# A change to a kernel

A Trainium2 kernel in Tile. Each change is traced through the code before it is run; then its result is given, and at the end why.

## The inputs

From the reference program:

~~~python
D_MODEL = 2048
BATCH = 1
SEQ = 256
DEPTH = 1
HEAD_DIM = 64
N_HEADS_TOTAL = D_MODEL // HEAD_DIM
N_HEADS_A = N_HEADS_TOTAL // 4
N_KV_A = N_HEADS_A // 4
N_HEADS_B = N_HEADS_TOTAL // 4
N_HEADS_C = N_HEADS_TOTAL // 2
BLOCK = 128
WINDOW_A = 128
DILATED_PAIRS = ((128, 1), (512, 4), (2048, 16))
N_BUCKETS = 32
T5_MAX_DIST = 2048
D_FF = 256 * (-(-(8 * D_MODEL // 3) // 256))
CONV_WIDTH = 3
EPS = 1e-6
NEG_INF = -1e30
A_Q = N_HEADS_A * HEAD_DIM
A_KV = N_KV_A * HEAD_DIM
B_W = N_HEADS_B * HEAD_DIM
C_W = N_HEADS_C * HEAD_DIM
IN_WIDTH = A_Q + 2 * A_KV + 3 * B_W + 3 * C_W
MIX_WIDTH = A_Q + B_W + C_W
DEPTH_2 = 2
GRID_W = 64
CTX_LEN = 256
N_MIXERS = 2
N_POOL_LAYERS = (DEPTH_2 + N_MIXERS - 1) // N_MIXERS
N_MLA_LAYERS = DEPTH_2 // N_MIXERS
POOL_WIDTH = D_MODEL
POOL_GROUPS = 4
POOL_GROUP_DIM = POOL_WIDTH // POOL_GROUPS
POOL_WINDOWS = (2, 4, 8, 16)
MLA_HEADS = 16
Q_LORA_RANK = 512
KV_LORA_RANK = 512
QK_NOPE_DIM = 128
QK_ROPE_DIM = 64
V_HEAD_DIM = 128
def setup_inputs(seed=0):
    out = dict(first_inputs(seed))
    for name, value in second_inputs(seed + 1).items():
        if name != "x":
            out[name + "_2"] = value
    return out
def setup_inputs(seed=0):
    import zlib
    import numpy as np
    out = dict(_drawn_inputs(seed))
    spreads = {}
    factors = {'a_q_gain': 6.169,
     'a_k_gain': 7.846,
     'a_sinks': 40.955,
     'c_q_gain': 4.794,
     'c_k_gain': 5.183,
     'mix_out_gain': 3.412,
     'ffn_norm': 4.783,
     'conv_b': 4.823,
     'ada_b_2': 35.284,
     'pool_b_grp_2': 64.0,
     'mla_q_norm_2': 34.713,
     'ctx_2': 2.82,
     'pre_norm_2': 5.004,
     'post_norm_2': 8.0,
     'pool_scale_2': 8.0,
     'mla_kv_norm_2': 8.0}
    for name, (base, spread) in spreads.items():
        noise = np.random.default_rng([zlib.crc32(name.encode()), seed]).standard_normal(out[name].shape)
        drawn = base * np.exp(spread * noise) if base else spread * noise
        out[name] = __import__('jax').numpy.asarray(drawn.astype(out[name].dtype))
    for name, factor in factors.items():
        out[name] = (out[name] * factor).astype(out[name].dtype)
    return out
~~~

## The kernel

This version passes the check below. Parts that the changes do not touch are left out, as marked.

~~~python
import math
from collections import deque
from contextlib import ExitStack
import numpy as np
import concourse.bass as bass
import concourse.tile as tile
from concourse import mybir
from concourse._compat import with_exitstack
F32 = mybir.dt.float32
F32R = mybir.dt.float32r
AF = mybir.ActivationFunctionType
ALU = mybir.AluOpType
AX = mybir.AxisListType
PSUM = bass.MemoryType.PSUM
P = 128
S = 256
D = 2048
KD = D // P
# ... lines 19 to 47 left out
class Weights:
    RAW, SPL = 5, 3
    LEAD, SLEAD = 4, 2
    def __init__(self, nc, pool, units):
        self.nc, self.pool, self.units = nc, pool, units
        self.raw, self.hi, self.lo = {}, {}, {}
# ... lines 54 to 56 left out
    def _load(self, u):
        key, src, ab, kind = self.units[u]
        t = self.pool.tile([P, 1024], F32, tag="wraw", name=f"wr{u}", bufs=self.RAW)
        n = ab[0] * ab[1]
        self.raw[u] = t
        if len(src.shape) == 4:
            dst = t[:, :n].rearrange("p (a h b) -> p a h b", a=src.shape[1], h=src.shape[2])
            for i in range(src.shape[1]):
                self.nc.sync.dma_start(dst[:, i], src[:, i])
        else:
            self.nc.sync.dma_start(t[:, :n].rearrange("p (a b) -> p a b", a=ab[0]), src)
    def _split(self, u):
        key, src, ab, kind = self.units[u]
# ... lines 70 to 74 left out
        raw = self.raw[u]
        self.nc.scalar.copy(hi[:, :n], raw[:, :n])
        self.nc.vector.tensor_sub(lo[:, :n], raw[:, :n], hi[:, :n].bitcast(F32))
        self.hi[u], self.lo[u] = hi, lo
    def load(self, n):
        while self.loaded < n:
            self._load(self.loaded)
            self.loaded += 1
    def split_to(self, n):
        while self.split < n:
# ... lines 85 to 91 left out
    def next(self, key):
        u = self.i
        k, src, ab, kind = self.units[u]
        assert k == key, (k, key)
        self.i += 1
        self._ahead(u)
        n = ab[0] * ab[1]
        def v(t):
            return t[:, :n].rearrange("p (a b) -> p a b", a=ab[0])
        if kind == "split":
            r = v(self.hi.pop(u)), v(self.lo.pop(u))
            self.raw.pop(u)
            return r
        return v(self.raw.pop(u))
class Pipe:
    def __init__(self, every=1):
        self.queue, self.active, self.done, self.every = deque(), [], False, every
    def run(self):
        t = 0
        while self.queue or self.active or not self.done:
            for it in self.active:
                f = it[0][it[1]]
                it[1] += 1
                if f is not None:
                    f()
            self.active = [it for it in self.active if it[1] < len(it[0])]
            if self.queue and t % self.every == 0:
                item = self.queue.popleft()
                self.active.append([item, 1])
                if item[0] is not None:
                    item[0]()
            t += 1
            yield
class Kernel:
    def __init__(self, ctx, tc, io, out):
        self.ctx, self.tc, self.nc, self.io, self.out = ctx, tc, tc.nc, io, out
        self.uid = 0
# ... lines 129 to 135 stand in the diff
        kw.setdefault("bufs", 1)
        return (stack or self.ctx).enter_context(self.tc.tile_pool(name=name, reuse_waits="tile", **kw))
    def name(self, s):
        self.uid += 1
        return f"{s}_{self.uid}"
    def bank(self, b):
        return self.psum.tile([P, 512], F32, tag=f"b{b}", name=self.name(f"b{b}"))
    def vec(self, name, i):
        o = VOFF[name] + i
        return self.cols[:, o : o + 1]
    def work(self, tag, shape, dt=F32, bufs=2):
        return self.wk.tile([P] + list(shape), dt, tag=tag, name=self.name(tag), bufs=bufs)
    def transpose(self, out, in_):
        self.nc.tensor.transpose(out, in_, self.ident)
    def rstd(self, r, n):
        g = self.nc.gpsimd
        g.tensor_scalar(r, r, 1.0 / n, EPS, op0=ALU.mult, op1=ALU.add)
        e = self.nhalf
        if len(r.shape) == 3:
            e = e[:, : r.shape[1] * r.shape[2]].rearrange("p (a b) -> p a b", a=r.shape[1])
        else:
            e = e[:, : r.shape[1]]
        g.tensor_tensor(r, r, e, op=ALU.pow)
    def later(self, gen):
        self.bg.append(gen)
        if self.lastly in self.bg:
            self.bg.remove(self.lastly)
            self.bg.append(self.lastly)
        return gen
    def steps(self, n=1):
        for _ in range(n):
            for g in list(self.bg):
                try:
                    next(g)
                except StopIteration:
                    self.bg.remove(g)
    def tick(self, n=1):
        while (self.W.peek() or ("",))[0] in ("ada", "adv"):
            self.ada_unit()
        self.steps(n)
    def finish(self, *gens):
        while any(g in self.bg for g in gens) if gens else self.bg:
            self.steps()
    def xs(self, bank, xh, xl, wh, wl, first, last):
        mm = self.nc.tensor.matmul
        mm(bank, xh, wh, start=first, stop=False)
        mm(bank, xh, wl, start=False, stop=False)
        mm(bank, xl, wh, start=False, stop=last)
    def to_T(self, src, kts, gain, dst, banks, shift=None, each=2, made=None):
        waiting = []
        for i in range(0, len(kts) + each, each):
            parts = []
            for j, kt in enumerate(kts[i : i + each]):
                pt = self.bank(banks[(i + j) % len(banks)])
                for tt in range(2):
                    self.transpose(pt[:, tt * P : tt * P + P], src(tt)[:, (i + j) * P : (i + j + 1) * P])
                parts.append((pt, kt))
# ... lines 193 to 198 left out
    def split_T(self, parts, kts, gain, dst, shift=None):
        nc = self.nc
        ts = []
        for ps, kt in zip(parts, kts):
            hi = dst(kt)[0]
            if shift is None:
                nc.scalar.activation(hi, ps[:, :S], AF.Copy, scale=gain(kt))
                continue
            t = self.work("tsh", [256], bufs=4)
            ts.append(t)
            if kt % 2:
                nc.scalar.activation(t, ps[:, :S], AF.Identity, scale=gain(kt), bias=shift(kt))
                nc.scalar.copy(hi, t)
            else:
                nc.scalar.activation(hi, ps[:, :S], AF.Identity, scale=gain(kt), bias=shift(kt))
        for i, (ps, kt) in enumerate(zip(parts, kts)):
            hi, lo = dst(kt)
            if shift is None:
                nc.vector.scalar_tensor_tensor(lo, ps[:, :S], gain(kt), hi.bitcast(F32), op0=ALU.mult, op1=ALU.subtract)
                continue
            if kt % 2 == 0:
                nc.vector.tensor_scalar(ts[i], ps[:, :S], gain(kt), shift(kt), op0=ALU.mult, op1=ALU.add)
            nc.vector.tensor_sub(lo, ts[i], hi.bitcast(F32))
    def setup(self):
        nc, io = self.nc, self.io
        self.cp = self.pool("const")
        self.psum = self.pool("psum", space=PSUM)
# ... lines 226 to 228 left out
        self.T = self.big.tile([P, KD, 2, 2, S], F32R, name="T")
        self.cst = cp.tile([P, NCST], F32, name="cst")
        nc.scalar.dma_start(self.cst[:, 0:128], io["cst"][:, 0:128])
# ... lines 232 to 235 left out
        fvec = io["fvec"].rearrange("(a p) c -> p a c", p=P)
# ... lines 237 to 245 left out
        self.cT = cp.tile([P, KD, 32], F32, name="cT")
# ... lines 247 to 252 left out
        xv = io["x"].rearrange("(t p) d -> p t d", p=P)
        self.W = Weights(nc, self.wp, _units(io))
        for c in range(4):
            sl = slice(c * 512, c * 512 + 512)
            nc.sync.dma_start(self.x0[:, :, sl], xv[:, :, sl])
            self.W.load(c + 1)
        nc.scalar.dma_start(fv[:, 1:], fvec[:, 1:])
        self.nsink = cp.tile([P, 8], F32, name="nsink")
        nc.gpsimd.dma_start(self.nsink, io["a_sinks"].partition_broadcast(P))
        self.tab = self.x0p.tile([33, 24], F32, name="tab")
        self.G = self.x0p.tile([33, 2, 384], F32, name="G")
        nc.gpsimd.dma_start(self.tab[:32, :], io["rel_bias_table"])
        nc.gpsimd.memset(self.tab[32:33, :], 1.0)
        nc.gpsimd.dma_start(self.G, io["onehot"].rearrange("r (g c) -> r g c", g=2))
        nc.gpsimd.dma_start(self.cst[:, 128:], io["cst"][:, 128:])
        for a, n in ((0, 1), (1, NVT - 1)):
            pt = self.bank(3 - a)
            for i in range(n):
                self.transpose(pt[:, i * P : (i + 1) * P], fv[:, a + i, :])
            nc.vector.tensor_copy(self.cols[:, a * P : (a + n) * P], pt[:, : n * P])
            yield
    def ada_unit(self):
        nc = self.nc
        key = self.W.peek()
        w = self.W.next(key)
        if key[0] == "adv":
            return self.ada_vector(key, w)
        _, l, cg, q = key
        if q == 0:
            self.ada_ps = self.bank(7)
        for j in range(4):
            nc.tensor.matmul(
                self.ada_ps[32 * j : 32 * j + 32, :256], self.cT[:, 4 * q + j, :], w[:, j, :], start=q == 0, stop=q == 3
            )
        if q == 3:
            self.later(self.ada_cols(l, cg, self.ada_ps))
    def ada_vector(self, key, w):
# ... lines 290 to 297 stand in the diff
            c = self.cT[:, k, v : v + 1]
            if k == 0:
                nc.vector.tensor_scalar(acc[:, v], w[:, 0, :], c, None, op0=ALU.mult)
# ... lines 301 to 326 stand in the diff
            )
    def ada_bias(self, l, cg, n, t, b=None):
        sl = slice(2 * cg, 2 * cg + 2 * n) if b is None else slice(2 * cg + b, 2 * cg + 2 * n, 2)
        o = VOFF["ada_b"] + 48 * l
        bias = self.cols[:, o : o + 48][:, sl]
        self.nc.vector.tensor_tensor(
            self.adaC[:, l, sl, :], t, bias.unsqueeze(2).to_broadcast([P, bias.shape[1], 2]), op=ALU.add
        )
        if b != 0:
            self.ada_ready.update((l, cg + i) for i in range(n))
    def ada_cols(self, l, cg, ps):
        nc = self.nc
        row = self.wka.tile([P, 256], F32, tag="adar", name=self.name("adar"), bufs=2)
        nc.scalar.copy(row, ps[:, :256])
        yield
        while self.b6_held:
            yield
        pt = self.bank(6)
        for b in range(2):
            self.transpose(pt[:, b * P : b * P + P], row[:, b * P : b * P + P])
        t = self.wka.tile([P, 2, 2], F32, tag="adat", name=self.name("adat"), bufs=2)
        nc.vector.tensor_reduce(
            t, pt[:, :256].rearrange("p (b q r) -> p b r q", b=2, q=4)[:, :, 0:2, :], axis=AX.X, op=ALU.add
        )
        self.ada_bias(l, cg, 1, t)
    def bias_tables(self):
        nc = self.nc
        scr = self.scr = self.tc.dram_tile([24, 384], F32, name="vrow")
        heads = ((0, 8), (8, 16))
        ps = [self.bank(4 + i) for i in range(2)]
        for i, (h0, n) in enumerate(heads):
            nc.tensor.matmul(ps[i][:n, :384], self.tab[:, h0 : h0 + n], self.G[:, i, :], start=True, stop=True)
        yield
        for i, (h0, n) in enumerate(heads):
            vr = self.x0p.tile([16, 384], F32, name=f"vr{i}")
            nc.vector.tensor_copy(vr[:n, :], ps[i][:n, :384])
            nc.gpsimd.dma_start(scr[h0 : h0 + n, :], vr[:n, :])
    def hankel(self, dst, h0, n):
        src = self.scr[h0 : h0 + n, :]
        ap = bass.AP(src.tensor, src.offset, [[1, P], [384, n], [1, 256]])
        self.nc.gpsimd.dma_start(dst, ap)
    def mixing(self):
        nc, io, W = self.nc, self.io, self.W
        mm = nc.tensor.matmul
        st = ExitStack()
        xv = io["x"].rearrange("(t p) d -> p t d", p=P)
# ... lines 373 to 377 left out
        def x0_T():
            yield from self.to_T(
                lambda tt: xt[:, tt, :], list(range(KD)), lambda k: self.vec("attn_norm", k),
# ... lines 381 to 395 left out
        def group(key, cols, ku, nku):
# ... lines 397 to 399 left out
            for u in range(nku):
                while u * ku + ku - 1 not in x_ready:
                    self.steps()
                wh, wl = W.next((key, u))
                for tt in range(2):
                    for i in range(ku):
                        k = u * ku + i
                        self.xs(
                            banks[tt][:, :cols],
                            self.T[:, k, 0, 0, tt * P : tt * P + P], self.T[:, k, 1, 0, tt * P : tt * P + P],
                            wh[:, i, :], wl[:, i, :], k == 0, k == KD - 1,
# ... lines 411 to 414 left out
        self.steps()
        W.split_to(1)
        self.steps()
        W.split_to(2)
        self.steps()
# ... lines 420 to 446 left out
        def chunk_T(banks, gain, scale, dst):
            qn = self.work("qn", [2, 512], bufs=1)
            ids, bk = banks
            if gain is not None:
                sq = self.work("sq", [2, 512], bufs=1)
                ss = self.work("qss", [2, 8])
# ... lines 453 to 487 left out
        def soft_items(nheads, kT_of, qT, v_of, H, y_of, y0, sink, after):
            sh = {}
            def item(h):
# ... lines 491 to 499 left out
                def s1():
                    if c == 0:
                        sh["den"] = self.work("den", [2, 4], bufs=3)
                        sh["nm"] = self.work("nm", [2, 4], bufs=3)
# ... lines 504 to 506 left out
                    nz = st_["nz"] = self.work("nz", [384], bufs=5)
# ... lines 508 to 514 left out
                def s2():
                    pr = st_["pr"] = self.work("pr", [384], bufs=4)
# ... lines 517 to 521 left out
                def s3():
                    if sink is not None:
                        t = st_["es"] = self.work("es", [2, 4])
# ... lines 525 to 533 left out
                def s5():
                    pT = st_["pT"] = self.work("pT", [384], bufs=3)
# ... lines 536 to 559 left out
        def stick_items(qT, kT, V, y, after):
            sh = {}
            def item(h):
# ... lines 563 to 569 left out
                def s1():
                    z = st_["z"] = self.work("nz", [384], bufs=5)
                    nc.vector.tensor_add(z, st_["s"][:, :384], self.maskB)
                    na = st_["na"] = self.work("pr", [384], bufs=4)
# ... lines 574 to 588 left out
                def s5():
                    a = st_["a"] = self.work("pT", [384], bufs=3)
# ... lines 591 to 612 left out
        def norm_mix(y, w, k0):
            n = w // P
            ss = self.work("mss", [2, 2], bufs=1)
            r = self.work("mr", [2])
# ... lines 617 to 627 left out
            for k in range(k0, k0 + n, 2):
# ... lines 629 to 642 left out
                items.append([None] * 4 + [s4, s5])
# ... lines 644 to 650 left out
        def queue_after(gens, items):
            while any(g in self.bg for g in gens):
# ... lines 653 to 676 left out
        def a_kv():
            ss = self.work("qss", [2, 8])
            sq = self.work("sq", [2, 512], bufs=1)
            kn = self.work("qn", [2, 2, 128], bufs=1)
# ... lines 681 to 688 left out
            for tt in range(2):
                for sw in range(2):
                    src, r = hd(bk[tt][:, :128]), ss[:, tt, :2]
                    if sw:
                        src, r = src[:, ::-1, :], r[:, ::-1]
                    nc.vector.tensor_tensor(
                        hd(kn[:, sw, tt, :]), src, r.unsqueeze(2).to_broadcast([P, 2, HD]), op=ALU.mult
# ... lines 696 to 706 left out
        def y_a():
            if not ya:
                assert 15 in ready
                ya.append(ap.tile([P, 2, 1024], F32, tag="yC", name="yA"))
# ... lines 711 to 717 left out
        for hf in range(2):
            banks = {}
            for n, (u, cg) in enumerate(WO_ORDER):
                ks = WO_K[2 * u : 2 * u + 2]
                while not set(ks) <= ready:
                    self.steps()
# ... lines 724 to 739 left out
                wh, wl = W.next(("wo", hf, u, cg))
                for tt in range(2):
                    for i, k in enumerate(ks):
# ... lines 743 to 747 left out
                        if hf == 0 and u < 6 and (tt, i) in (((0, 0), (1, 0)) if n < 4 else ((0, 0), (0, 1), (1, 0))):
                            self.steps()
# ... lines 750 to 761 left out
                    self.sumsq(self.XR[:, tt, c * 512 : c * 512 + 512], self.ssq[:, tt, c : c + 1])
            prev = parts[i : i + 2]
            yield
    def x1_T(self, hf, after):
        while after in self.bg:
            yield
        for c in (2 * hf, 2 * hf + 1):
            yield from self.to_T(
                lambda tt: self.XR[:, tt, c * 512 : c * 512 + 512], list(range(4 * c, 4 * c + 4)), lambda k: self.vec("ffn_norm", k),
                lambda k: (self.T[:, k, 0, 0, :], self.T[:, k, 1, 0, :]), [0, 1, 2, 3] if not hf else [2, 3, 4, 5], made=self.h_ready,
            )
    def sumsq(self, src, acc):
        self.nc.scalar.activation(self.junk, src, AF.Square, accum_out=acc)
    def mod_cols(self, l, v, name):
        g = self.cp.tile([P, KD], F32, name=name)
        o = VOFF["pre"] + KD * l
        self.nc.vector.scalar_tensor_tensor(
            g, self.adaC[:, l, 16:32, v], 1.0, self.cols[:, o : o + KD], op0=ALU.add, op1=ALU.mult
        )
        return g
    def ffn(self):
        nc, io, W = self.nc, self.io, self.W
        st = ExitStack()
        T = self.T
        fp = self.pool("ffn", st)
        wk = self.wk = self.pool("ffn_w", st)
        r_bc = fp.tile([P, S], F32, name="r_bc")
        o = VOFF["c"]
        nc.scalar.activation(self.cT[:, :, 0:2], self.cols[:, o : o + 32].rearrange("p (v k) -> p k v", v=2), AF.Silu)
        def row_scale():
            ss = fp.tile([P, 2], F32, name="ss1")
            while len(self.h_ready) < KD:
                yield
            yield
            nc.vector.tensor_reduce(ss, self.ssq, axis=AX.X, op=ALU.add)
            self.rstd(ss, D)
# ... lines 798 to 804 stand in the diff
        rs = self.later(row_scale())
        act = fp.tile([P, max(FFN_SEGS), 2, S], F32R, name="act")
# ... lines 807 to 813 stand in the diff
            for t, b in zip(ts, banks):
                nc.vector.tensor_add(t, t, b[:, 0:256])
            yield
            for t in ts:
                nc.gpsimd.tensor_tensor(t, t, r_bc, op=ALU.mult)
            yield
            for i, t in enumerate(ts):
                u = self.work("cu", [S], bufs=10)
                nc.scalar.activation(u, t, AF.Identity, scale=self.vec("conv_w", 176 + f + i), bias=self.vec("conv_b", f + i))
                us.append(u)
            yield
            for d in (1, 2):
                for i, (t, u) in enumerate(zip(ts, us)):
                    nc.vector.scalar_tensor_tensor(
                        u[:, d:], t[:, : S - d], self.vec("conv_w", 88 * (2 - d) + f + i), u[:, d:], op0=ALU.mult, op1=ALU.add
                    )
            yield
        def gate_step(banks, f, keep):
            us = []
            yield from conv(banks, f, us)
            for u in us:
                nc.scalar.activation(u, u, AF.Silu)
            keep.extend(us)
        def up_step(banks, f, keep, a):
            us = []
            yield from conv(banks, NFB + f, us)
            for i, u in enumerate(us):
                nc.vector.tensor_mul(u, u, keep[i])
            yield
            for i, u in enumerate(us):
                nc.scalar.copy(act[:, a + i, 0, :], u)
            yield
            for i, u in enumerate(us):
                nc.vector.tensor_sub(act[:, a + i, 1, :], u, act[:, a + i, 0, :].bitcast(F32))
        rot = [-1]
        def bank():
            rot[0] += 1
            return self.bank(rot[0] % 6)
        f0 = 0
        for si, n in enumerate(FFN_SEGS):
            last = si == len(FFN_SEGS) - 1
            if si == 1:
                self.later(self.ctx_norm(st))
            made = {}
            for a in range(0, n, 2):
                keep = []
                for half in range(2):
                    banks = [bank() for i in range(2)]
                    for u in range(4):
                        while 4 * u + 3 not in self.h_ready:
                            self.steps()
                        wh, wl = W.next(("up", f0 + a, half, u))
                        for i in range(2):
                            for kk in range(4):
# ... lines 868 to 872 left out
                                nc.tensor.matmul(
                                    banks[i][:, :256], wl[:, kk, i * P : i * P + P], T[:, k, 0, 0, :],
                                    start=False, stop=k == KD - 1, skip_group_check=True,
# ... lines 876 to 883 left out
            for hf in range(2):
                banks = {}
                for u in range(n // 2):
                    self.finish(made[u])
                    for cg in range(2):
# ... lines 889 to 891 left out
                        wh, wl = W.next(("down", si, hf, u, cg))
# ... lines 893 to 903 left out
        while any(o is not g for o in self.bg):
            self.steps()
        st.close()
    def ctx_norm(self, st):
# ... lines 908 to 910 left out
        nc.sync.dma_start(xc, self.io["ctx"].rearrange("(t p) d -> p t d", p=P))
# ... lines 912 to 925 left out
        while not all((0, i) in self.ada_ready for i in range(16)):
# ... lines 927 to 929 left out
        for k in range(KD):
            while self.b6_held:
                yield
            self.b6_held = True
# ... lines 934 to 941 left out
            self.b6_held = False
            yield
    def pooling(self):
        nc, io, W, T = self.nc, self.io, self.W, self.T
# ... lines 946 to 949 left out
        def products(banks, key, rhs, nk, sl=slice(0, 512), steps=1, ready=None):
            for u in range(nk // 4):
                while ready is not None and 4 * u + 3 not in ready:
                    self.steps()
                wh, wl = W.next(key + (u,))
# ... lines 955 to 962 left out
                self.tick(steps)
# ... lines 964 to 972 left out
        def lat_norm():
            while self.x2_done in self.bg:
# ... lines 975 to 988 left out
            yield from self.to_T(
                lambda tt: xn[:, tt, :], list(range(KD)), lambda k: self.g0[:, k : k + 1],
# ... lines 991 to 994 left out
        for half in range(2):
            products(first[half], ("pc", 0, half), h_of, KD, slice(256, 512), 2)
        products(first[0], ("pu", 0, 0), h_of, KD, slice(0, 256), 2, n_ready)
# ... lines 998 to 1004 left out
        zy = yp.tile([P, KD, 512], F32, tag="zy", name="zy")
# ... lines 1006 to 1010 left out
        def pool_step(banks, g, pT, i0):
            w = POOL_WINDOWS[g]
            left, right = w // 2, w - 1 - w // 2
            us, ps = [], []
            for bank in banks:
# ... lines 1016 to 1018 left out
                us.append(u)
            yield
            for u in us:
                src, n, o = u, S + w - 1, 8 - left
                step = 1
                while step < w:
                    n -= step
                    s = self.work("ps", [2, S + 16], bufs=2)
                    nc.vector.tensor_add(s[:, :, :n], src[:, :, o : o + n], src[:, :, o + step : o + step + n])
                    src, o = s, 0
# ... lines 1029 to 1032 left out
                p = self.work("pp", [2, S], bufs=2)
                nc.vector.scalar_tensor_tensor(p, s[:, :, :S], 1.0 / w, u[:, :, 8 : 8 + S], op0=ALU.mult, op1=ALU.subtract)
                ps.append(p.rearrange("p h t -> p (h t)"))
                yield
            for i, p in enumerate(ps):
                nc.scalar.copy(pT[:, i0 + i, 0, :], p)
            yield
            for i, p in enumerate(ps):
# ... lines 1041 to 1054 left out
        def to_out():
# ... lines 1056 to 1061 left out
            for f0 in range(0, KD, 2):
                while f0 + 1 not in z_ready:
# ... lines 1064 to 1072 left out
        for g in range(4):
            pT = pp.tile([P, 4, 2, 512], F32R, tag="pT", name=f"pT{g}")
            gens = []
            for half in range(2):
                if g == 0:
                    banks = first[half]
                    if half:
                        products(banks, ("pu", 0, half), h_of, KD, slice(0, 256))
                else:
                    banks = pair()
                    products(banks, ("pu", g, half), h_of, KD)
                gens.append(self.later(pool_step(banks, g, pT, 2 * half)))
            for half in range(2):
                banks = pair()
                products(banks, ("pg", g, half), h_of, KD)
                gens.append(self.later(gate_step(banks, 4 * g + 2 * half)))
# ... lines 1089 to 1091 left out
            for half in range(2):
                banks = [self.bank(4 + 2 * half + i) for i in range(2)] if g == 3 else pair()
                products(banks, ("pr", g, half), lambda k, h: pT[:, k, h, :], 4, steps=3 if g == 3 else 1)
                gens.append(self.later(grp_step(banks, 4 * g + 2 * half)))
        def evac(banks, cg):
            sl = slice(cg * 512, cg * 512 + 512)
            while gr in self.bg:
# ... lines 1099 to 1104 left out
        def close_layer(v, before):
            while before in self.bg:
# ... lines 1107 to 1141 left out
            yield from self.to_T(
                lambda t: y[:, 2 * v + t, :], list(range(KD)), lambda k: g1[v][:, k : k + 1],
# ... lines 1144 to 1146 left out
        def xs_unit(banks, tts, wh, wl, u, half=False):
            for tt in tts:
                for i in range(2):
                    k = 2 * u + i
                    sl = slice((tt % 2) * P, (tt % 2) * P + P)
                    self.xs(
                        banks[tt], T[:, k, 0, tt // 2, sl], T[:, k, 1, tt // 2, sl], wh[:, i, :], wl[:, i, :],
                        k == 0, k == KD - 1,
                    )
                if half and tt % 2 == 0:
                    self.steps()
        for cg in range(2):
            banks = {tt: self.bank(4 * cg + tt) for tt in range(4)}
            for u in range(8):
                while not {2 * u, 2 * u + 1} <= out_ready:
                    self.steps()
                wh, wl = W.next(("po", cg, u))
                xs_unit(banks, range(4), wh, wl, u, cg == 0)
                self.tick()
                if cg == 0 and u == 1:
# ... lines 1167 to 1171 left out
                    nc.gpsimd.dma_start(xc, io["ctx"].rearrange("(t p) d -> p t d", p=P))
# ... lines 1173 to 1187 left out
        for v in range(2):
            for cg in (2, 3):
                banks = {2 * v + t: self.bank(4 * v + 2 * (cg - 2) + t) for t in range(2)}
                for u in range(8):
                    wh, wl = W.next(("po", cg, v, u))
# ... lines 1193 to 1195 left out
            done.append(self.later(close_layer(v, g)))
# ... lines 1197 to 1201 left out
    def gate_rows(self, l, v, dst, banks):
        nc = self.nc
        gp = self.work("gpc", [KD], bufs=2)
        o = VOFF["post"] + KD * l
        nc.vector.tensor_mul(gp, self.adaC[:, l, 32:48, v], self.cols[:, o : o + KD])
        prev = None
        for c in range(5):
            ds = []
            if c < 4:
                for k in range(4 * c, 4 * c + 4):
                    if k % 2 == 0:
                        t = self.work("tsh", [256], bufs=4)
                    d = t[:, k % 2 * P : k % 2 * P + P]
                    nc.vector.tensor_scalar(d, self.ident, gp[:, k : k + 1], None, op0=ALU.mult)
                    ds.append(d)
            if prev:
                ps = self.bank(banks[c % len(banks)])
                for b, d in enumerate(prev):
                    nc.tensor.matmul(ps[:, b * P : b * P + P], self.ones, d, start=True, stop=True)
                nc.scalar.copy(dst[:, c * 512 - 512 : c * 512], ps)
            prev = ds
            yield
    def mla(self):
        nc, io, W, T = self.nc, self.io, self.W, self.T
        mm = nc.tensor.matmul
        def lat_pair(key, rhs, nk, banks, half=False):
            for u in range(nk // 4):
                wh, wl = W.next(key + (u,))
                for i in range(2):
# ... lines 1231 to 1236 left out
                    if half and i == 0:
                        self.steps()
# ... lines 1239 to 1241 left out
        for u in range(8):
            wh, wl = W.next(("mq", u))
            for tt in range(2):
                for i in range(2):
                    k = 2 * u + i
                    sl = slice(tt * P, tt * P + P)
                    self.xs(cq_banks[tt], T[:, k, 0, 0, sl], T[:, k, 1, 0, sl], wh[:, i, :], wl[:, i, :], k == 0, k == KD - 1)
                if tt == 0:
                    self.steps()
            self.tick()
        g_banks = {}
        for f, ids in ((0, (0, 1)), (2, (6, 7))):
            g_banks[f] = [self.bank(i) for i in ids]
            lat_pair(("mg", f), lambda k: T[:, k, :, 0, :], KD, g_banks[f], True)
# ... lines 1256 to 1263 left out
        nc.gpsimd.dma_start(rope, io["rope"])
        cosT, sinT = rope[:, 0:256], rope[:, 256:512]
        sg = bp.tile([P, KD, S], F32, name="sg1")
        def wq(tag, shape, bufs=2):
# ... lines 1268 to 1275 left out
        def rows_T(src, gain, dst, banks):
            n = len(src)
            ss = self.work("ss", [4], bufs=1)[:, :n]
            t = self.work("rows", [4, 512], bufs=1)
            for tt in range(n):
                self.sumsq(src[tt], ss[:, tt : tt + 1])
# ... lines 1282 to 1284 left out
            for tt in range(n):
                nc.vector.tensor_scalar(t[:, tt, :], src[tt], ss[:, tt : tt + 1], None, op0=ALU.mult)
# ... lines 1287 to 1299 left out
        def gates(fs, banks=None):
            for f in fs:
                b = [self.bank(i) for i in banks[f]] if banks else pair()
                lat_pair(("mg", f), lambda k: T[:, k, :, 0, :], KD, b)
# ... lines 1304 to 1316 left out
        for cg in range(2):
# ... lines 1318 to 1320 left out
            for u in range(8):
                wh, wl = W.next(("mkv", cg, u))
                for tt in range(4):
                    for i in range(2):
                        k = 2 * u + i
                        sl = slice((tt % 2) * P, (tt % 2) * P + P)
                        self.xs(
                            banks[tt][:, :288], T[:, k, 0, tt // 2, sl], T[:, k, 1, tt // 2, sl], wh[:, i, :], wl[:, i, :],
                            k == 0, k == KD - 1,
# ... lines 1330 to 1352 left out
        def kv_step(before):
            while before in self.bg:
# ... lines 1355 to 1359 left out
            k2 = self.work("k2", [4, 2, 64], bufs=1)
# ... lines 1361 to 1368 left out
            kr = self.work("kr", [S], bufs=1)
# ... lines 1370 to 1374 left out
        def exp_table():
            while g in self.bg:
# ... lines 1377 to 1411 left out
        def k_nope(j):
            banks = pair()
            wh, wl = W.next(("uk", j))
            for i in range(2):
# ... lines 1416 to 1421 left out
                if i == 0:
                    self.steps()
# ... lines 1424 to 1432 left out
        def values_of(j):
            banks = pair()
            wh, wl = W.next(("uv", j))
            for tt in range(4):
# ... lines 1437 to 1440 left out
                if tt == 1:
                    self.steps()
            self.tick()
            while done[0] < 2 * (j - VB + 1):
                self.steps()
# ... lines 1446 to 1449 left out
        def started(n):
            while begun[0] < n:
                self.steps()
# ... lines 1453 to 1518 left out
        def queue_heads(j):
            need = [gens["qr", j // 2], gens["qn", j], gens["k", j], gens["v", j]]
            while any(g in self.bg for g in need):
# ... lines 1522 to 1532 left out
        self.steps()
        for hf in range(2):
# ... lines 1535 to 1553 left out
            for u in range(8):
                while not {2 * u, 2 * u + 1} <= ready:
                    self.steps()
                for cg in range(2):
# ... lines 1558 to 1560 left out
                    wh, wl = W.next(("mo", hf, u, cg))
                    for tt in range(2):
                        for i in range(2):
                            k = 2 * u + i
                            sl = slice(tt * P, tt * P + P)
                            self.xs(
                                banks[cg, tt], T[:, k, 0, 0, sl], T[:, k, 1, 0, sl], wh[:, i, :], wl[:, i, :],
                                k == 0, k == KD - 1,
                            )
                        if not hf and tt == 0:
                            self.steps()
# ... lines 1572 to 1579 left out
            def y_evac(banks, hf, before=None, cgs=(0, 1), then=None):
                while before in self.bg:
# ... lines 1582 to 1620 left out
    edge = np.ones((4, 16), f)
    for g, w in enumerate(POOL_WINDOWS):
        left, right = w // 2, w - 1 - w // 2
        for t in range(left):
            edge[g, t] = f(w) / f(right + 1 + t)
        for j in range(right):
            edge[g, 8 + j] = f(w) / f(w - 1 - j)
    edge = np.broadcast_to(edge.reshape(1, 64), (P, 64))
    cst = np.concatenate([ident, triU, ones, m0, m1, sel, edge], axis=1)
    d = np.arange(384) - 127
    dd = np.maximum(d, 0)
    half = NBUCK // 2
    large = half + (
        np.log(np.maximum(dd, 1).astype(f) / f(half)) / f(math.log(T5_MAX / half)) * f(NBUCK - half)
    ).astype(np.int32)
    bucket = np.where(dd < half, dd, np.minimum(large, NBUCK - 1))
    n_c = (dd <= 128).astype(f) + (dd % 4 == 0) + (dd % 16 == 0)
    n_a = (dd <= 127).astype(f)
    hot = np.zeros((33, 2, 384), f)
    for g, n in enumerate((n_a, n_c)):
        ok = (d >= 0) & (d < S) & (n > 0)
        hot[bucket, g, np.arange(384)] = ok
        hot[32, g] = np.where(ok, np.log(np.maximum(n, 1)), NEG)
    return cst.astype(f), hot.reshape(33, 768)
def _rope():
    f = np.float32
    t = np.arange(S)
    n = ROPE // 4
    freqs = f(ROPE_BASE) ** (-np.arange(n, dtype=f) / f(n))
    d = np.arange(P) % ROPE
    place = np.where((d < ROPE // 2)[:, None], (t // GRID_W)[None, :], (t % GRID_W)[None, :]).astype(f)
    ang = (place * freqs[d % n][:, None]).astype(f)
    sign = np.where(np.arange(P) % 32 < 16, f(-1), f(1))[:, None]
    return np.concatenate([np.cos(ang), sign * np.sin(ang)], axis=1).astype(f)
_CST, _HOT = _consts()
# ... lines 1656 to 1662 stand in the diff
            main.append(((key, u), src, (kn, c), "split"))
    def modulation(l, cg):
# ... lines 1665 to 1679 stand in the diff
        ("cq1", 2816, 512, 2), ("ck1", 3840, 512, 2), ("cv1", 4864, 512, 2),
        ("bq", 768, 512, 2), ("bk", 1280, 512, 2), ("bv", 1792, 512, 2), ("akv", 512, 256, 4), ("aq", 0, 512, 2),
    ):
        cols(key, w, c0, c, kn, KD)
    w = io["w_out"]
    for hf in range(2):
        for u, cg in WO_ORDER:
            k, c = WO_K[2 * u], (2 * hf + cg) * 512
            main.append((("wo", hf, u, cg), w[k * P : (k + 2) * P, c : c + 512].rearrange("(k p) c -> p k c", p=P), (2, 512), "split"))
    n_attn = len(main)
    w = io["w_up"]
    f0 = 0
    for si, n in enumerate(FFN_SEGS):
        for a in range(0, n, 2):
            for half in range(2):
                for u in range(4):
                    c = half * DFF + (f0 + a) * P
                    main.append((("up", f0 + a, half, u), w[u * 512 : (u + 1) * 512, c : c + 256].rearrange("(k p) c -> p k c", p=P), (4, 256), "split"))
        for hf in range(2):
            for u in range(n // 2):
                for cg in range(2):
                    r, c = (f0 + 2 * u) * P, (2 * hf + cg) * 512
                    main.append((("down", si, hf, u, cg), io["w_down"][r : r + 256, c : c + 512].rearrange("(k p) c -> p k c", p=P), (2, 512), "split"))
        f0 += n
    def feat(key, w, c0, nk):
        for u in range(nk // 4):
            main.append((key + (u,), w[u * 512 : (u + 1) * 512, c0 : c0 + 256].rearrange("(k p) c -> p k c", p=P), (4, 256), "split"))
    n_ffn = len(main)
    w = io["pool_w_in"]
    for g in range(4):
        for half in range(2):
            if g == 0:
                feat(("pc", 0, half), w, 256 * half, KD)
        for half in range(2):
            feat(("pu", g, half), w, 512 * g + 256 * half, KD)
        for half in range(2):
            feat(("pg", g, half), w, D + 512 * g + 256 * half, KD)
        for half in range(2):
            feat(("pr", g, half), io["pool_w_grp"][g], 256 * half, 4)
    n_pool = len(main)
    def rows2(key, w, u, c):
        main.append((key, w[u * 256 : u * 256 + 256, c : c + 512].rearrange("(k p) c -> p k c", p=P), (2, 512), "split"))
    for cg in range(2):
        for u in range(8):
            rows2(("po", cg, u), io["pool_w_out"], u, cg * 512)
    for v in range(2):
        for cg in (2, 3):
            for u in range(8):
                rows2(("po", cg, v, u), io["pool_w_out"], u, cg * 512)
    w = io["mla_w_in"]
    cols("mq", w, 0, 512, 2, KD)
    def gates(fs):
        for f in fs:
            feat(("mg", f), w, 1088 + f * P, KD)
    gates(range(0, 8, 2))
    for cg in range(2):
        for u in range(8):
            main.append((("mkv", cg, u), w[u * 256 : u * 256 + 256, 512 + cg * 288 : 800 + cg * 288].rearrange("(k p) c -> p k c", p=P), (2, 288), "split"))
    gates(range(8, KD, 2))
    wq = io["mla_w_uq"].rearrange("(k p) (h c) -> p k h c", p=P, c=192)
    wk = io["mla_w_ukv"].rearrange("(k p) (h c) -> p k h c", p=P, c=256)
    for j in range(8):
        if j % 2 == 0:
            main.append((("uqr", j // 2, 0), wq[:, :, 2 * j : 2 * j + 4, 128:192], (4, 256), "split"))
        main.append((("uk", j), wk[:, :, 2 * j : 2 * j + 2, 0:128], (4, 256), "split"))
        main.append((("uqn", j, 0), wq[:, :, 2 * j : 2 * j + 2, 0:128], (4, 256), "split"))
        main.append((("uv", j), wk[:, :, 2 * j : 2 * j + 2, 128:256], (4, 256), "split"))
    for hf in range(2):
        for u in range(8):
            for cg in range(2):
                rows2(("mo", hf, u, cg), io["mla_w_out"], u, (2 * hf + cg) * 512)
# ... lines 1751 to 1758 stand in the diff
    return out
@with_exitstack
def tile_kernel(ctx: ExitStack, tc: tile.TileContext, *aps):
    nc = tc.nc
    io = dict(zip(_INS, aps))
    ctx.enter_context(tc.manual_schedule())
    K = Kernel(ctx, tc, io, aps[len(_INS)])
    K.start = K.setup()
    next(K.start)
    K.mixing()
    K.ffn()
    K.spill = tc.dram_tile([S, D], F32, name="x2s")
    K.pooling()
    K.mla()
_INS = [
    "x", "ctx", "w_in", "w_out", "w_up", "w_down", "ada_w", "pool_w_in", "pool_w_grp", "pool_w_out",
    "mla_w_in", "mla_w_uq", "mla_w_ukv", "mla_w_out", "rel_bias_table", "a_sinks", "fvec", "cst", "onehot", "rope",
]
def _arrays(inputs):
    i = {k: np.asarray(v) for k, v in inputs.items()}
    two = lambda a: np.concatenate([a.reshape(-1), a.reshape(-1)])
    parts = {
        "c": i["c_2"], "c_ctx": i["c_ctx_2"], "attn_norm": i["attn_norm"], "aq": two(i["a_q_gain"]),
        "ak": two(i["a_k_gain"]), "cq": two(i["c_q_gain"]), "ck": two(i["c_k_gain"]), "mix": i["mix_out_gain"],
        "ada_b": i["ada_b_2"], "ffn_norm": i["ffn_norm"], "conv_b": i["conv_b"], "conv_w": i["conv_w"],
        "pre": i["pre_norm_2"], "b_grp": i["pool_b_grp_2"], "pool_scale": i["pool_scale_2"],
        "q_norm": i["mla_q_norm_2"], "kv_norm": i["mla_kv_norm_2"],
        "post": i["post_norm_2"],
    }
    flat = [parts[n].reshape(-1) for n, _ in _VEC]
    n = sum(a.size for a in flat)
    flat.append(np.zeros(NVEC * P - n, np.float32))
    return {
        "x": i["x"].reshape(S, D), "ctx": i["ctx_2"].reshape(S, D), "w_in": i["w_in"][0], "w_out": i["w_out"][0],
        "w_up": i["w_up"][0], "w_down": i["w_down"][0], "ada_w": i["ada_w_2"], "pool_w_in": i["pool_w_in_2"][0],
# ... lines 1794 to 1797 left out
def kernel(**inputs):
# ... lines 1799 to 1803 left out
    for name in _INS:
        a = np.ascontiguousarray(made[name])
        arrays[f"in_{name}"] = a
        args.append(nc.dram_tensor(f"in_{name}", a.shape, mybir.dt.from_np(a.dtype), kind="ExternalInput").ap())
    args.append(nc.dram_tensor("out_x", (S, D), F32, kind="ExternalOutput").ap())
# ... lines 1809 to 1812 left out
~~~

## The check

Each version is built for the chip and then run in the instruction-level simulator with its race detector on. The run must end, and the outputs must be finite and agree with the reference within bounds. A version can fail by a data race, a semaphore race, a deadlock, NaN or inf, wrong values, a read of memory that it has not written, or a refusal by the build. The simulator fills memory that was never written with NaN and refuses most reads of bytes that still belong to an earlier tile. Tile gives a tile its slot at its first write; tiles of one tag take their slots in the order in which the code first writes them, while other ready work may be reordered; a deadlock over slots is found when the kernel is built.

## Change 1, to the kernel above

~~~diff
--- before.py
+++ after.py
@@ -129,7 +129,7 @@
         self.bg = []
         self.lastly = None
         self.ada_ready = set()
-        self.ada_last = None
+        self.acc_free = True
         self.b6_held = False
         self.h_ready = set()
     def pool(self, name, stack=None, **kw):
@@ -290,8 +290,9 @@
         nc = self.nc
         _, l, cg, k = key
         if k == 0:
-            if self.ada_last in self.bg:
-                next(self.ada_last)
+            while not self.acc_free:
+                self.steps()
+            self.acc_free = False
             self.ada_acc = self.wk.tile([P, 2, 1024], F32, tag="acc", name=self.name("acc"), bufs=1)
         acc = self.ada_acc
         for v in range(2):
@@ -301,26 +302,29 @@
             else:
                 nc.vector.scalar_tensor_tensor(acc[:, v], w[:, 0, :], c, acc[:, v], op0=ALU.mult, op1=ALU.add)
         if k == KD - 1:
-            self.ada_last = self.later(self.ada_sum(l, cg, acc))
+            self.later(self.ada_sum(l, cg, acc))
     def ada_sum(self, l, cg, acc):
         yield
-        ps = self.bank(7)
+        while self.b6_held:
+            yield
+        self.b6_held = True
+        ps = self.bank(6)
         for v in range(2):
             for j in range(4):
                 self.nc.tensor.matmul(
                     ps[32 * j : 32 * j + 32, v * 256 : v * 256 + 256], self.ones[:, 0:32], acc[:, v, j * 256 : j * 256 + 256],
                     start=True, stop=True,
                 )
+        self.acc_free = True
         yield
         row = self.junk
         self.nc.scalar.copy(row, ps)
         yield
-        while self.b6_held:
-            yield
         pt = self.bank(6)
         for i in range(4):
             self.transpose(pt[:, i * P : i * P + P], row[:, i * P : i * P + P])
         yield
+        self.b6_held = False
         for b in range(2):
             self.ada_bias(
                 l, cg, 4, pt.rearrange("p (v b j r) -> p j b v r", v=2, b=2, j=4)[:, :, b, :, 0], b
@@ -798,7 +802,7 @@
             yield
             ps = self.bank(6)
             for tt in range(2):
-                d = self.work("ct", [S], bufs=8)
+                d = self.work("ct", [S], bufs=7)
                 nc.vector.tensor_scalar(d[:, :P], self.ident, ss[:, tt : tt + 1], None, op0=ALU.mult)
                 nc.tensor.matmul(ps[:, tt * P : tt * P + P], self.ones, d[:, :P], start=True, stop=True)
             nc.scalar.copy(r_bc, ps[:, :S])
@@ -807,7 +811,7 @@
         def conv(banks, f, us):
             ts = []
             for b in banks:
-                t = self.work("ct", [S], bufs=8)
+                t = self.work("ct", [S], bufs=7)
                 nc.scalar.copy(t, b[:, 256:512])
                 ts.append(t)
             yield
@@ -1656,7 +1660,7 @@
 _ROPE = _rope()
 NCST = _CST.shape[1]
 def _units(io):
-    main, ada = [], deque()
+    main, ada, adv = [], deque(), deque()
     def cols(key, w, c0, c, kn, nk):
         for u in range(nk // kn):
             src = w[u * kn * P : (u + 1) * kn * P, c0 : c0 + c].rearrange("(k p) c -> p k c", p=P)
@@ -1665,15 +1669,17 @@
         for q in range(4):
             src = io["ada_w"][l, q * 512 : (q + 1) * 512, cg * 256 : (cg + 1) * 256]
             ada.append((("ada", l, cg, q), src.rearrange("(k p) c -> p k c", p=P), (4, 256), "raw"))
-    for l in range(2):
-        for cg in range(16):
-            modulation(l, cg)
-    adv = deque()
+    def modulation_by_rows(l, cg):
+        for k in range(KD):
+            src = io["ada_w"][l, k * P : (k + 1) * P, cg * 256 : (cg + 4) * 256]
+            adv.append((("adv", l, cg, k), src.rearrange("(k p) c -> p k c", p=P), (1, 1024), "raw"))
+    for cg in range(16):
+        modulation(0, cg)
+    for cg in range(0, 16, 4):
+        modulation_by_rows(1, cg)
     for l in range(2):
         for cg in (16, 20):
-            for k in range(KD):
-                src = io["ada_w"][l, k * P : (k + 1) * P, cg * 256 : (cg + 4) * 256]
-                adv.append((("adv", l, cg, k), src.rearrange("(k p) c -> p k c", p=P), (1, 1024), "raw"))
+            modulation_by_rows(l, cg)
     w = io["w_in"]
     for key, c0, c, kn in (
         ("cq0", 2304, 512, 2), ("ck0", 3328, 512, 2), ("cv0", 4352, 512, 2),
@@ -1751,8 +1757,11 @@
     out = []
     for i, m in enumerate(main):
         out.append(m)
-        if n_attn + 2 <= i < n_ffn - 4 and i % 2 == 0 and ada:
-            out.append(ada.popleft())
+        if n_attn + 2 <= i < n_ffn - 4:
+            if len(adv) > 64 and i % 2 == 0 and (m[0][0] == "down" or not ada):
+                out.append(adv.popleft())
+            elif ada and i % 2 == 0:
+                out.append(ada.popleft())
         elif n_ffn + 12 <= i and adv:
             out.append(adv.popleft())
     assert not ada and not adv, (len(ada), len(adv))
~~~

### Trace

1. Hunks in order.
   - `__init__`: `ada_last` becomes `acc_free = True`.
   - `ada_vector`: at `k == 0` it spins `self.steps()` until `acc_free`, then clears the flag. The `acc` tile is [P,2,1024] F32, 8 KiB per partition, bufs 1.
   - `ada_sum`: products move from bank 7 to bank 6. `b6_held` is taken before them and dropped after the transposes' yield, and `acc_free` is set after the matmuls.
   - `ffn`: tag "ct" goes from 8 to 7 slots at both allocation sites.
   - `_units`: columns 0..15 of layer 1 go by rows ("adv", (1,1024)) instead of "ada".
   - Interleave: during the feed-forward an "adv" is taken at even "down" units, or anywhere even once `ada` is empty, while `len(adv) > 64`.

2. Do the counts empty both deques?
   - Main units: nine 512-wide blocks of 8, akv 4, aq 8, plus the "wo" units. That is 84, plus 32 if `WO_ORDER` has 16 pairs, so n_attn is 116.
   - Feed-forward: NFB = 5632/128 = 44. "up" units 22·2·4 = 176 and "down" units 22·2·2 = 88, 264 in all, so n_ffn = 380.
   - Even i from 118 to 374: 129 places. Even "down" places are 44 less 376 and 378, so 42; even "up" places are 88 less 116, so 87.
   - `ada` holds 16·4 = 64 and takes the first 64 even "up" places. That leaves 23 "up" plus 42 "down" = 65 places for the 64 "adv" above the threshold.
   - One place is spare, and the last pop falls at i = 372. The other 64 go from n_ffn + 12 onward, as before. The final assertion holds.

3. Are the operands right in the new place? The row source `[k*P:(k+1)*P, cg*256:(cg+4)*256]` is a literal 1024-wide slice and gives (1,1024). In `ada_vector`, `c = self.cT[:, k, v : v + 1]` reads columns 0:2, which the Silu at the start of `ffn` writes before any "adv". `self.wk` is "ffn_w" there, so `acc` comes from a live pool.

4. Can the bank change stall? In the feed-forward `ada_ps = self.bank(7)` stays open over q = 0..3, and "adv" now falls between those units. Bank 7 products in `ada_sum` would stand on PE behind an unfinished group, and the move to bank 6 removes that. The bank rotation `rot[0] % 6` uses only 0..5.
   - `ctx_norm` takes and drops `b6_held` around its work, yielding after the drop. Whether `ada_sum` stands before or after it in `bg`, it sees a free flag at some step.
   - `ada_cols` uses bank 6 only with the flag clear, writing and reading it within one step.
   - `row_scale` takes bank 6 unflagged, but it runs at the first h_ready, before any "down" unit, so no `ada_sum` exists then.

5. Can one `ada_sum` block itself on bank 6? The first tile is written by 8 matmuls and read by `nc.scalar.copy(row, ps)`. The second tile's transposes come after that copy in program order, so PE waits on an ACT instruction already issued. The flag falls just before `ada_bias` reads `pt`, but those two reads are issued in the same generator step, so any later bank 6 tile follows them.

6. Does the `acc_free` spin end? The last generator reaches `self.acc_free = True` after its yields and flag waits, and `self.steps()` advances it. The spin is reached through `tick`, whose printed callers are main code rather than generators, so no generator re-enters itself. The new `acc` is first written on DVE after the matmuls reading the old one were issued on PE.

7. Are 7 "ct" slots enough? One `conv` holds two from its copy to the d loop, five steps. A half has 4 units, each presumably with one step (the tail lines are left out). Two overlapping convs hold 4 slots; `row_scale` adds at most 2. The peak is at most 6, below 7. Extra spin steps only shorten the overlap.

8. Does `row = self.junk` survive from the copy to the transposes one step later? `sumsq` also writes `self.junk`. Tile orders the accesses, but a `sumsq` issued in between would change the values.
   - The last feed-forward group is pushed after unit 372, with copy near 374 and transposes near 375. The last half's evacuation follows unit 379, so its squares come later.
   - A group ending at a segment's end could meet `ctx_norm`, started at `si == 1`. This needs the first segment to supply exactly 16 places (n = 16), and it depends on lines 912 to 925 and `FFN_SEGS`, which are left out. It stays an unproved risk.

9. Pooling: the last "adv" comes after main n_ffn + 75, in the "pg" units of g = 3. Steps after 75, 76 and 77 give first yield, matmuls and copy. The "pr" first half uses banks 4 and 5 with `steps=3`, which covers transposes and bias before banks 6 and 7 are taken. The latent normalisation has finished its transposes by unit n_ffn + 11, since `n_ready` gates "pu" half 0. The step count equals the old one with the flag free.

10. Consumers: `ctx_norm` waits for `(0, i)` in `ada_ready`, which now completes after 64 of the 87 even "up" places. The closing loop `while any(o is not g for o in self.bg)` drains it and `ada_sum` before `st.close()`. Columns 0..15 of layer 1 are still done by the end of the feed-forward.

11. Space: `acc` adds 8192 bytes to the feed-forward pool and "ct" returns 1024, net 7168. Other tiles' sizes are left out, so the total cannot be formed.

12. Weighing: counts, banks, flags and slots all close. The riskiest new access is `ada_sum` in the feed-forward, closed for bank 6 by `self.b6_held = True` and for `acc` by `self.acc_free = True`. Space and the shared `junk` row remain open on unseen lines, with no printed line showing failure. The forecast is a pass; next likeliest are a space refusal and wrong values through `junk`.

Verdict before the run: it passes the check (chance of passing: 72 in 100).

### Result

The version passed the check.

## Why change 1 passed

A near version deadlocked:

~~~text
DeadlockException: Deadlock detected!
Tile b7_487_6950 (needed by I-6951, InstMatmult from kernel.py::310) is waiting for a slot of tag 'b7' of pool 'psum' (bufs=1); all of that tag's slots are held by b7_470_6605.
Tile acc_488_6984 (needed by I-6985, InstTensorScalarPtr from kernel.py::300) is waiting for a slot of tag 'acc' of pool 'ffn_w' (bufs=1); all of that tag's slots are held by acc_392_5002.
Tile wr303_7028 (needed by I-7029, InstDMACopy from kernel.py::67) is waiting for a slot of tag 'wraw' of pool 'weights' (bufs=5); all of that tag's slots are held by wr296_6906, wr299_6959, wr300_6977, wr301_6992, wr302_7010.
[cut]
~~~

From that version to this one (the hunks that bear on the fault; 4 others are left out):

~~~diff
--- before.py
+++ after.py
@@ -130,5 +130,5 @@
         self.lastly = None
         self.ada_ready = set()
-        self.ada_last = None
+        self.acc_free = True
         self.b6_held = False
         self.h_ready = set()
@@ -291,6 +291,7 @@
         _, l, cg, k = key
         if k == 0:
-            if self.ada_last in self.bg:
-                next(self.ada_last)
+            while not self.acc_free:
+                self.steps()
+            self.acc_free = False
             self.ada_acc = self.wk.tile([P, 2, 1024], F32, tag="acc", name=self.name("acc"), bufs=1)
         acc = self.ada_acc
@@ -302,8 +303,11 @@
                 nc.vector.scalar_tensor_tensor(acc[:, v], w[:, 0, :], c, acc[:, v], op0=ALU.mult, op1=ALU.add)
         if k == KD - 1:
-            self.ada_last = self.later(self.ada_sum(l, cg, acc))
+            self.later(self.ada_sum(l, cg, acc))
     def ada_sum(self, l, cg, acc):
         yield
-        ps = self.bank(7)
+        while self.b6_held:
+            yield
+        self.b6_held = True
+        ps = self.bank(6)
         for v in range(2):
             for j in range(4):
@@ -312,14 +316,14 @@
                     start=True, stop=True,
                 )
+        self.acc_free = True
         yield
         row = self.junk
         self.nc.scalar.copy(row, ps)
         yield
-        while self.b6_held:
-            yield
         pt = self.bank(6)
         for i in range(4):
             self.transpose(pt[:, i * P : i * P + P], row[:, i * P : i * P + P])
         yield
+        self.b6_held = False
         for b in range(2):
             self.ada_bias(
~~~

The place most likely to break is bank 7 during the feed-forward. `self.ada_ps = self.bank(7)` opens a group at `q == 0` and its reader comes only after `q == 3`, while change 1 now places "adv" units between those four.

The near version made its products with `ps = self.bank(7)`. Its message says b7_487, needed by an InstMatmult, waits for b7_470, and acc_488 waits for acc_392. The consecutive names 487 and 488 point to the old products being issued before the new `acc`. Those matmuls stand on the in-order PE queue ahead of the remaining `ada` matmuls that would let bank 7 be read and freed. acc_392 stays held by the blocked products, and the wraw waits follow, likely through weights not yet consumed.

Here the products use `ps = self.bank(6)` under `self.b6_held = True`, so no open modulation group lies in their path. `while not self.acc_free` lets a new `acc` begin only after the old one's matmuls are issued.

In the kernel before change 1, "adv" units came only from `n_ffn + 12` on, with `ada` already used up, so no bank 7 group was open. The deciding rule here is one slot per bank tag (the message's `bufs=1`) with PE matmuls kept in program order by the kernel's `tc.manual_schedule()`.

On a chip. No chip run of this version is shown, and a pass in the simulator leaves that open.

The trace in hindsight. The forecast was right. Step 4 decided it: bank 7 products behind an unfinished group is the fault the near version met, and step 6 covers the `acc` side.

Step 4 has one false clause: `row_scale` "runs at the first h_ready". It waits `while len(self.h_ready) < KD`, so for all 16 entries; its conclusion, before any "down" unit, still holds.

The counts recompute: 129 places, 65 for 64 "adv", last pop at 372, 80 pooling units with 75 in the last "pg", net 7168 bytes.

Steps 7, 8 and 11 rested on left-out lines. The pass settles the space doubt, the "ct" slots and, for this input, the `junk` row.

To carry over. When units that use a one-slot PSUM bank are newly interleaved with a group spread over several units on that bank, check whether the new matmuls can be issued between the group's opening and its reader. Check too that a forced advance for a one-slot accumulator cannot issue them there.
